# A change to a kernel

A Trainium2 kernel in raw Bass. Each change is traced through the code before it is run; then its result is given, and at the end why.

## The inputs

From the reference program:

~~~python
D_MODEL = 1024
BATCH = 1
SEQ = 256
DEPTH = 2
HEAD_DIM = 64
N_Q_A = 16
N_KV_A = 2
GROUP_A = N_Q_A // N_KV_A
WINDOW = 128
BLOCK = 128
N_H_B = 16
ROT_DIM = HEAD_DIM // 4
ROPE_THETA = 500000.0
D_FF = -(-8 * D_MODEL // (3 * 256)) * 256
N_MIXERS = 2
N_A = (DEPTH + 1) // 2
N_B = DEPTH // 2
QKV_A = (N_Q_A + 2 * N_KV_A) * HEAD_DIM
QKV_B = 3 * N_H_B * HEAD_DIM
EPS = 1e-6
DEPTH_2 = 1
D_MIX = D_MODEL
D_A = D_MIX // 2
D_B = D_MIX - D_A
N_HEADS_A = 8
HEAD_DIM_A = D_A // N_HEADS_A
N_GROUPS_B = 8
GROUP_DIM_B = D_B // N_GROUPS_B
CHUNK = 128
CONV_WIDTH = 31
D_IN = 2 * D_A + 2 * D_B
D_FF_2 = -(-8 * D_MODEL // (3 * 256)) * 256
N_MOD = 6
_drawn_inputs = setup_inputs
def setup_inputs(seed=0):
    out = dict(first_inputs(seed))
    for name, value in second_inputs(seed + 1).items():
        if name != "x":
            out[name + "_2"] = value
    return out
def setup_inputs(seed=0):
    import zlib
    import numpy as np
    out = dict(_drawn_inputs(seed))
    spreads = {}
    factors = {'ada_b': 3.793,
     'norm1_g': 4.121,
     'q_norm_a': 8.0,
     'k_norm_a': 8.0,
     'sinks_a': 6.178,
     'b_in_2': 6.057,
     'a_ln_g_2': 18.811,
     'a_ln_b_2': 43.473,
     'b_conv_b_2': 4.953,
     'b_gn_g_2': 7.866,
     'b_gn_b_2': 40.211,
     'out_norm_a_g_2': 3.547,
     'out_norm_b_g_2': 2.994,
     'a_spatial_b_2': 4.201,
     'norm2_g_2': 4.137,
     'ada_f_b_2': 2.717}
    for name, (base, spread) in spreads.items():
        noise = np.random.default_rng([zlib.crc32(name.encode()), seed]).standard_normal(out[name].shape)
        drawn = base * np.exp(spread * noise) if base else spread * noise
        out[name] = __import__('jax').numpy.asarray(drawn.astype(out[name].dtype))
    for name, factor in factors.items():
        out[name] = (out[name] * factor).astype(out[name].dtype)
    return out
~~~

## The kernel

This version passes the check below. Parts that the changes do not touch are left out, as marked.

~~~python
from contextlib import ExitStack
import numpy as np
import concourse.bass as bass
from concourse import mybir
F32 = mybir.dt.float32
F32R = mybir.dt.float32r
BF16 = mybir.dt.bfloat16
I32 = mybir.dt.int32
ALU = mybir.AluOpType
ACT = mybir.ActivationFunctionType
AX_X = mybir.AxisListType.X
P = 128
D = 1024
T = 256
KT = D // P
# ... lines 16 to 39 left out
U0 = starts(UNITS)
# ... lines 41 to 49 left out
QA_GROUPS = [[0], [1, 2, 3, 4], [5, 6, 7, 8]]
# ... lines 51 to 88 left out
    for base in (0, HD):
# ... lines 90 to 99 left out
    for base in (0, HD):
# ... lines 101 to 122 left out
def build(nc, a, out):
    ctx = ExitStack()
    with ctx:
        def sb(name, shape, dt=F32, stack=ctx):
            return stack.enter_context(nc.sbuf_tensor(name, shape, dt))
        def ps(name, shape):
            return ctx.enter_context(nc.psum_tensor(name, shape, F32))
        def sem(name):
            return ctx.enter_context(nc.semaphore(name))
        RAW = sb("RAW", [P, 4, 2048])
        WH = sb("WH", [P, 4, 2048], F32R)
        WL = sb("WL", [P, 4, 2048], F32R)
        ADA = sb("ADA", [P, 2, 4, 512])
        ACC = sb("ACC", [P, 2, 512])
        X = sb("X", [P, KT, T])
        XH = sb("XH", [P, KT, T], F32R)
        XL = sb("XL", [P, KT, T], F32R)
        TMP = sb("TMP", [P, KT, T])
        CONST = sb("CONST", [P, K_W])
        VC = sb("VC", [P, N_ROWS])
        MOD = sb("MOD", [P, 160])
        COND = sb("COND", [P, 2 * KT])
# ... lines 145 to 150 stand in the diff
        s1 = ExitStack()
        with s1:
            VROWS = sb("VROWS", [P, ROW_TILES, P], F32, s1)
            CROWS = sb("CROWS", [2 * KT, P], F32, s1)
            CTMP = sb("CTMP", [P, T_W], F32, s1)
            POSI = sb("POSI", [P, T], I32, s1)
            ANG = sb("ANG", [P, 4, T], F32, s1)
            COS = sb("COS", [P, T], F32, s1)
            SIN = sb("SIN", [P, T], F32, s1)
# ... lines 160 to 214 left out
        M = ps("M", [P, 8, T])
        AUX = ps("AUX", [P, 8, T])
# ... lines 217 to 223 left out
        def cc(i):
            return CONST[:, K0["cols"] + i:K0["cols"] + i + 1]
        def vc(name, i, n=1):
            return VC[:, COL[name] + i:COL[name] + i + n]
        def mod(layer, chunk, i, n=1):
            at = layer * 48 + chunk * 8 + i
            return MOD[:, at:at + n]
        IDENT, ROTM, BLK, ONES, TNEG, ONEG = (kc(n) for n in ("ident", "rot", "blk", "ones", "tneg", "oneg"))
        XTOK = TMP[:, :, :].rearrange("p (m a) t -> p m (a t)", m=2)
        landed = [sem(f"landed{i}") for i in range(4)]
        h_ready, l_ready, w_used, bank_done = sem("h_ready"), sem("l_ready"), sem("w_used"), sem("bank_done")
# ... lines 235 to 241 stand in the diff
        crows_in, const_in, early_rows_in, late_rows_in, x_in, pos_in, misc_in = (
            sem(n) for n in ("crows_in", "const_in", "early_rows_in", "late_rows_in", "x_in", "pos_in", "misc_in"))
        c_turned, cond_ready, rows_turned, vc_ready, x_turned = (sem(n) for n in ("c_turned", "cond_ready", "rows_turned", "vc_ready", "x_turned"))
        masks_ready, ang_v, ang_s, trig_ready, sink_ready, gain_ready = (
            sem(n) for n in ("masks_ready", "ang_v", "ang_s", "trig_ready", "sink_ready", "gain_ready"))
        qa_sq, qa_gain, qa_ssq, qa_std, qa_rs, qa_spread, qa_n, qa_rot, qa_c, qa_t2, qa_q, ks_t, ks_ready, v_turn, v_turned, va_ready = (
            sem(n) for n in ("qa_sq", "qa_gain", "qa_ssq", "qa_std", "qa_rs", "qa_spread", "qa_n", "qa_rot", "qa_c", "qa_t2", "qa_q", "ks_t", "ks_ready", "v_turn", "v_turned", "va_ready"))
        sa_s, sa_m, sa_mr, sa_nm, sa_d, sa_p, sa_e, sa_t, sa_r, sa_pn, sa_tr, sa_ptc, sa_o = (
            sem(n) for n in ("sa_s", "sa_m", "sa_mr", "sa_nm", "sa_d", "sa_p", "sa_e", "sa_t", "sa_r", "sa_pn", "sa_tr", "sa_ptc", "sa_o"))
        qb_ev, sb_z, sb_zp, sb_az, sb_ex, sb_ln, sb_sp, sb_e, sb_a, sb_o = (
            sem(n) for n in ("qb_ev", "sb_z", "sb_zp", "sb_az", "sb_ex", "sb_ln", "sb_sp", "sb_e", "sb_a", "sb_o"))
        mx_in, mx_tril, mx_wt_t, mx_wt, mx_pad, mx_sg, mx_y0, cv_c, dg_ready, dg_used, cv_ready, ug_ready = (
            sem(n) for n in ("mx_in", "mx_tril", "mx_wt_t", "mx_wt", "mx_pad", "mx_sg", "mx_y0", "cv_c", "dg_ready", "dg_used", "cv_ready", "ug_ready"))
        v_x, v_g, v_mu, v_c, v_s2, v_sd, v_rs, v_n, v_b = (sem(n) for n in ("v_x", "v_g", "v_mu", "v_c", "v_s2", "v_sd", "v_rs", "v_n", "v_b"))
        gn_mu, gn_c, gn_sq, gn_var, gn_std, gn_rs, gn_spread, gn_n, yb_ready = (
            sem(n) for n in ("gn_mu", "gn_c", "gn_sq", "gn_var", "gn_std", "gn_rs", "gn_spread", "gn_n", "yb_ready"))
        sp_done, ya_t, ya_ready = sem("sp_done"), sem("ya_t"), sem("ya_ready")
        on_sq, on_ssq, on_std, on_rs, on_spread, on_t = (sem(n) for n in ("on_sq", "on_ssq", "on_std", "on_rs", "on_spread", "on_t"))
        xo_ready, o_turned, o_copied, o_stored = (sem(n) for n in ("xo_ready", "o_turned", "o_copied", "o_stored"))
# ... lines 261 to 294 left out
        def _(sp):
# ... lines 296 to 298 left out
            def ada_load(src, col, b, i=0, halves=(0, 1)):
                if not isinstance(col, int):
                    col = sp.snap(col)
                for h in halves:
# ... lines 303 to 306 left out
                    sp.dma_start(ADA[:, h, :, :], src[:, 4 * h:4 * h + 4, bass.ds(col, 512)]).then_inc(a_landed[h], 16)
# ... lines 308 to 314 left out
            def load_square(base, k, src, col, half=None):
                unit_free(base, k)
                s, t0 = slot(base, k), 4 * (k % 2 if half is None else half)
                for q in range(2):
                    sp.dma_start(RAW[:, s, 1024 * q:1024 * q + 1024].rearrange("p (t n) -> p t n", t=2),
                                 src[:, t0 + 2 * q:t0 + 2 * q + 2, col:col + 512]).then_inc(landed[s], 16)
            def load_gate_up(layer, base, k, col, i=0):
# ... lines 322 to 324 left out
                sp.dma_start(view[:, :, 0:256], gate_src[layer][:, t0:t0 + 4, bass.ds(col, 256)]).then_inc(landed[s], 16)
                sp.dma_start(view[:, :, 256:512], up_src[layer][:, t0:t0 + 4, bass.ds(col, 256)]).then_inc(landed[s], 16)
# ... lines 327 to 333 left out
            def feed_forward(layer):
                base, (b0, steps) = U0[f"gu{layer}"], GU_BLOCKS[layer]
                def step(i, before, first):
                    b = b0 + before
                    for k in range(4):
                        load_gate_up(layer, base + 4 * before, k, i * 512 + (512 * before + 256 * (k // 2)), i)
                        if k % 2 == 1:
                            col = i * 512 + 512 * (first % 12 + b - first)
# ... lines 342 to 401 left out
                sp.dma_start(out[0, m * P:(m + 1) * P, :], OUT[:, m, :]).then_inc(o_stored, 16)
            sp.wait_ge(o_stored, 32)
        @block.gpsimd
        def _(pool):
            pool.wait_ge(x_in, 16)
            pool.dma_start(CTMP[:, :], a["temp"]).then_inc(misc_in, 16)
# ... lines 408 to 413 stand in the diff
            for e in range(2):
                pool.dma_start(BSB[HD * e:HD * e + HD, :, :],
                               a["a_spatial_b_2"][0].rearrange("(j e) t -> e j t", e=2)[e].partition_broadcast(HD)).then_inc(mx_in, 16)
# ... lines 417 to 422 stand in the diff
            act.dma_start(POSI[:, :], a["positions"][0].partition_broadcast(P)).then_inc(pos_in, 16)
            def high(base, k, i=0):
                s = slot(base, k)
                act.wait_ge(landed[s], landed_by(base, k, i))
                if base + k >= 4:
                    act.wait_ge(w_used, base + k - 3 + 4 * i)
                act.activation(WH[:, s, :], RAW[:, s, :], ACT.Copy).then_inc(h_ready, 1)
            def wait_tile(stage, group, n, last_unit):
                if n < 2:
                    act.wait_ge(bank_done, BD[stage] + group + 1)
                else:
                    act.wait_ge(w_used, last_unit + 1)
            def norm(n, before=None):
                act.preload_act_table(ACT.Sqrt)
                for j in range(KT):
                    act.wait_ge(x_ready, KT * n + j + 1)
                    act.activation(TMP[:, j, :], X[:, j, :], ACT.Square).then_inc(sq_ready, 1)
                act.wait_ge(ssq_ready, n + 1)
                act.activation(STD[:, :], AUX[:, 0, 0:2], ACT.Sqrt, bias=cc(C_EPS)).then_inc(std_ready, 1)
                if before is not None:
                    before()
                for j in range(KT):
                    act.wait_ge(t_ready, KT * n + j + 1)
                    shift = mod(n // 2, 3 * (n % 2), j)
                    if n == 6:
                        act.activation(XO[:, j, :], TMP[:, j, :], ACT.Identity, bias=shift).then_inc(xo_ready, 1)
                    else:
                        act.activation(XH[:, j, :], TMP[:, j, :], ACT.Identity, bias=shift).then_inc(hh_ready, 1)
            def feed_forward(layer):
                base, m0, td = U0[f"gu{layer}"], FT * layer, BD[f"gu{layer}"]
                def gates(i, g):
                    for n in range(2):
                        act.wait_ge(bank_done, i * 2 + td + g + 1)
                        act.activation(TMP[:, 2 * g + n, :], M[:, 4 * g + n, :], ACT.Silu).then_inc(silu_ready, 1)
                def product_highs(i, g):
                    for n in range(2):
                        act.wait_ge(midf_ready, i * 4 + m0 + 2 * g + n + 1)
                        act.activation(MHF[:, bass.ds((i * 4 + 2 * g + n) * T, T)], TMP[:, 4 + 2 * g + n, :], ACT.Copy).then_inc(midh_ready, 1)
# ... lines 461 to 491 left out
            act.activation(COND[:, :], AUX[:, 0, 0:2 * KT], ACT.Silu).then_inc(cond_ready, 1)
# ... lines 493 to 499 left out
            for j in range(KT):
                act.wait_ge(x_turned, j // 2 + 1)
                act.activation(X[:, j, :], M[:, j, :], ACT.Copy).then_inc(x_ready, 1)
# ... lines 503 to 508 left out
            def qa_take(i):
                if i == 0:
                    act.wait_ge(w_used, 1)
# ... lines 512 to 515 left out
                act.activation(QSQ[:, i % 2, :], M[:, QA_PRODUCT[i], :], ACT.Square).then_inc(qa_sq, 1)
# ... lines 517 to 521 left out
                act.activation(rows, M[:, QA_PRODUCT[i], :], ACT.Copy, scale=gain).then_inc(qa_gain, 1)
            def qa_roots(g):
                n = len(QA_GROUPS[g])
                act.wait_ge(qa_ssq, QA_GROUPS[g][-1] + 1)
                act.activation(QSTD[:, g, 0:4 * n], AUX[:, 2 * (g % 2), 0:4 * n], ACT.Sqrt, bias=cc(C_EPS)).then_inc(qa_std, 1)
            act.wait_ge(gain_ready, 1)
            qa_take(0)
            act.activation(VTURN[:, :], M[:, 1, :], ACT.Copy).then_inc(v_turn, 1)
            qa_roots(0)
            act.wait_ge(v_turned, 1)
            act.activation(VA[:, :, :], M[:, 1, :].rearrange("p (m d) -> p m d", m=2), ACT.Copy).then_inc(va_ready, 1)
# ... lines 533 to 536 left out
            act.activation(KS[:, :], AUX[:, 4, :], ACT.Copy).then_inc(ks_ready, 1)
# ... lines 538 to 568 left out
            for b in range(8):
# ... lines 570 to 579 left out
                act.activation(XH[:, b, :], AUX[:, 4, :], ACT.Copy).then_inc(hh_ready, 1)
# ... lines 581 to 584 left out
            def qb_copy(g):
# ... lines 586 to 591 left out
                else:
                    for m in range(2):
                        if m == 0:
                            act.wait_ge(bank_done, BD["qkv_b"] + g + 1)
                        else:
                            act.wait_ge(w_used, base + 2 * g + 2)
# ... lines 598 to 609 left out
            def sb_high(t):
                act.wait_ge(sb_o, 2 * t + 2)
                act.activation((OH if t < 4 else XH)[:, t, :], AUX[:, 0, :], ACT.Copy).then_inc(hh_ready, 1)
# ... lines 613 to 661 left out
            for j in range(4):
                wait_tile("w_in", 0, j, base + 1)
                act.activation(SG[:, j, :], M[:, j, :], ACT.Sigmoid, bias=vc("b_in_2", 12 + j)).then_inc(mx_sg, 1)
# ... lines 665 to 671 left out
            for j in range(4):
                act.wait_ge(gn_c, j + 1)
                act.activation(TMP[:, 4 + j, :], CV[:, j, :], ACT.Square).then_inc(gn_sq, 1)
            act.wait_ge(gn_var, 1)
            act.activation(GSTD[:, :], AUX[:, 5, 0:16], ACT.Sqrt, bias=cc(C_EPS)).then_inc(gn_std, 1)
# ... lines 677 to 691 left out
            for j in range(4):
                act.wait_ge(yb_ready, j + 1)
                act.activation(TMP[:, 4 + j, :], SG[:, j, :], ACT.Square).then_inc(on_sq, 1)
            for j in range(4):
                wait_tile("w_in", 3, j, base + 7)
                act.activation(UG[:, j, :], M[:, 4 + j, :], ACT.Gelu, bias=vc("b_in_2", j)).then_inc(ug_ready, 1)
            def out_norm(turn):
# ... lines 699 to 703 left out
                for j in range(4):
                    act.wait_ge(on_t, 4 * turn + j + 1)
                    act.activation(XH[:, 4 * q + j, :], TMP[:, 4 * q + j, :], ACT.Copy).then_inc(hh_ready, 1)
# ... lines 707 to 709 left out
            for j in range(4):
                act.wait_ge(ya_ready, j + 1)
                act.activation(TMP[:, j, :], UG[:, j, :], ACT.Square).then_inc(on_sq, 1)
# ... lines 713 to 719 left out
        def _(dve):
            GAINS = [("norm1_g", 0), ("norm2_g", 0), ("norm1_g", 8), ("norm2_g", 8), ("norm1_g_2", 0),
                     ("norm2_g_2", 0), ("norm_f_g", 0)]
            def low(base, k, i=0):
                s = slot(base, k)
                dve.wait_ge(h_ready, base + k + 1 + 4 * i)
                dve.tensor_tensor(WL[:, s, :], RAW[:, s, :], WH[:, s, :], ALU.subtract).then_inc(l_ready, 1)
            def ada_sum(b, second, i=0, rows=range(KT)):
                for kt in rows:
                    w = EARLY[b if b < len(EARLY) else 0][:, kt, :]
                    scale = COND[:, KT * second + kt:KT * second + kt + 1]
                    if b < len(EARLY):
                        if kt % 4 == 0:
                            dve.wait_ge(early_landed[b][kt // 4], 16)
                    elif kt % 4 == 0:
                        dve.wait_ge(a_landed[kt // 4], 16 * (b + 1 - len(EARLY)) + 16 * i)
# ... lines 736 to 742 left out
                    else:
                        dve.wait_ge(a_chain, 8 * b + kt + 8 * i)
                        dve.scalar_tensor_tensor(out=acc, in0=w, scalar=scale, in1=acc,
                                                 op0=ALU.mult, op1=ALU.add).then_inc(a_chain, 1)
            def ada_bias(b, i=0):
                dve.wait_ge(acc_red, b + 1 + i)
                at = bass.ds(i * 4 + 4 * b, 4)
                dve.tensor_tensor(MOD[:, at], ADP, VC[:, at], ALU.add).then_inc(mod_ready, 1)
            def wait_tile(stage, group, n, last_unit):
                if n < 2:
                    dve.wait_ge(bank_done, BD[stage] + group + 1)
                else:
                    dve.wait_ge(w_used, last_unit + 1)
            def add_tile(layer, chunk, j, mods):
                if j == 0:
                    dve.wait_ge(mod_ready, mods)
                dve.scalar_tensor_tensor(out=X[:, j, :], in0=M[:, j, :], scalar=mod(layer, chunk, j), in1=X[:, j, :],
                                         op0=ALU.mult, op1=ALU.add).then_inc(x_ready, 1)
            def norm(n):
                dve.wait_ge(mod_ready, MODS_BY_NORM[n])
                if n > 0:
                    dve.wait_ge(t_ready, KT * n)
                if n == 1:
                    dve.wait_ge(vc_ready, ROW_TILES)
                name, at = GAINS[n]
                dve.scalar_tensor_tensor(out=COEF[:, :], in0=mod(n // 2, 3 * (n % 2) + 1, 0, KT), scalar=1.0,
                                         in1=vc(name, at, KT), op0=ALU.add, op1=ALU.mult).then_inc(coef_ready, 1)
                dve.wait_ge(std_ready, n + 1)
                dve.reciprocal(RSTD[:, :], STD[:, :]).then_inc(rstd_ready, 1)
                dve.wait_ge(coef_ready, n + 1)
                dve.wait_ge(rstd_spread, n + 1)
                fill = 3 * (n // 2) + 2 * (n % 2)
                for j in range(KT + 2):
                    if j < KT:
                        dve.scalar_tensor_tensor(out=TMP[:, j, :], in0=X[:, j, :], scalar=COEF[:, j:j + 1], in1=AUX[:, 1, :],
                                                 op0=ALU.mult, op1=ALU.mult).then_inc(t_ready, 1)
                    if j >= 2 and n < 6:
                        q = j - 2
                        dve.wait_ge(hh_ready, KT * fill + q + 1)
                        dve.scalar_tensor_tensor(out=XL[:, q, :], in0=TMP[:, q, :], scalar=mod(n // 2, 3 * (n % 2), q),
                                                 in1=XH[:, q, :], op0=ALU.add, op1=ALU.subtract).then_inc(xin_ready, 1)
# ... lines 784 to 846 left out
            def add_down(layer):
                for j in range(KT):
                    if j < KT - 2:
                        dve.wait_ge(bank_done, BD[f"dn{layer}"] + j // 2 + 1)
                    else:
                        dve.wait_ge(w_used, U0[f"dn{layer}"] + 11)
                    add_tile(layer, 5, j, MODS_BY_DOWN[layer])
            def add_out(stage, layer, g):
                last = U0[stage] + (2 + g if stage == "wo_b" else 2 * g + 1)
                for n in range(4):
                    wait_tile(stage, g, n, last)
# ... lines 858 to 866 left out
            dve.tensor_scalar(A1, A0, float(1 / (2 * np.pi)), ROUND, ALU.mult, ALU.add).then_inc(ang_v, 1)
            dve.wait_ge(ang_v, 3)
            dve.tensor_scalar(A2, A1, -ROUND, None, ALU.add).then_inc(ang_v, 1)
            for q, part in enumerate(two_pi_parts()):
                dve.wait_ge(ang_v, 4 + q)
                src, dst = (A0, A1) if q % 2 == 0 else (A1, A0)
                dve.scalar_tensor_tensor(out=dst, in0=A2, scalar=-part, in1=src, op0=ALU.mult, op1=ALU.add).then_inc(ang_v, 1)
# ... lines 874 to 886 left out
            dve.tensor_scalar(COS[:, :], COS[:, :], cc(C_ROPE), cc(C_KEEP), ALU.mult, ALU.add).then_inc(trig_ready, 1)
# ... lines 888 to 896 left out
            def qa_keys():
                dve.wait_ge(qa_spread, 1)
                dve.tensor_tensor(QN[:, 0, :], QA[:, 8, :], M[:, 2, :], ALU.mult).then_inc(qa_n, 1)
            def qa_rope(i):
# ... lines 901 to 908 left out
                dve.tensor_tensor(QT2[:, i % 2, :], AUX[:, 4, :], SIN[:, :], ALU.mult).then_inc(qa_t2, 1)
            def qa_add(i):
                dve.wait_ge(qa_t2, i + 1)
                dve.tensor_tensor(QA[:, QA_ROWS[i], :], QA[:, QA_ROWS[i], :], QT2[:, i % 2, :], ALU.add).then_inc(qa_q, 1)
# ... lines 913 to 935 left out
            def sa_max(b):
# ... lines 937 to 958 left out
                dve.tensor_tensor(small(2), sink, small(1), ALU.add).then_inc(sa_d, 1)
            def sa_divide(b):
# ... lines 961 to 965 left out
                dve.tensor_tensor(SM[:, p, 4, :], RS_SUM[:, p, :], SM[:, p, 3, :], ALU.add).then_inc(sa_t, 1)
                dve.wait_ge(sa_t, b + 1)
                dve.reciprocal(SM[:, p, 5, :], SM[:, p, 4, :]).then_inc(sa_r, 1)
            def attn_low(fill, b):
                dve.wait_ge(hh_ready, KT * fill + b + 1)
                o = AUX[:, 4, :] if fill == 1 else AUX[:, 0, :]
                high_, low_ = (OH, OL) if fill == 4 and b < 4 else (XH, XL)
                dve.tensor_tensor(low_[:, b, :], o, high_[:, b, :], ALU.subtract).then_inc(xin_ready, 1)
# ... lines 974 to 1000 left out
            def sb_abs(h):
# ... lines 1002 to 1007 left out
                dve.scalar_tensor_tensor(out=AZ[:, h % 3, :], in0=ZP[:, h % 3, :], scalar=-2.0, in1=z,
                                         op0=ALU.mult, op1=ALU.add).then_inc(sb_az, 1)
            def sb_plus(h):
# ... lines 1011 to 1013 left out
                dve.tensor_tensor(SP[:, h % 3, :], ZP[:, h % 3, :], AZ[:, h % 3, :], ALU.add).then_inc(sb_sp, 1)
# ... lines 1015 to 1060 left out
            for j in range(4):
                dve.wait_ge(mx_sg, j + 1)
                wait_tile("w_in", 1, j, base + 3)
                dve.scalar_tensor_tensor(out=Y0[:, j, CONV - 1:], in0=M[:, 4 + j, :], scalar=vc("b_in_2", 8 + j), in1=SG[:, j, :],
                                         op0=ALU.add, op1=ALU.mult).then_inc(mx_y0, 1)
# ... lines 1066 to 1071 left out
            def taps(lo, hi):
                with dve.Fori(lo, hi) as k:
                    for j in range(4):
                        src, w = tap(k, j)
                        dve.wait_ge(cv_c, k * 4 + (j - 3 - 4 * PE_TAPS))
                        dve.scalar_tensor_tensor(out=CV[:, j, :], in0=src, scalar=w, in1=CV[:, j, :],
                                                 op0=ALU.mult, op1=ALU.add).then_inc(cv_c, 1)
            dve.wait_ge(mx_pad, 1)
            dve.wait_ge(mx_y0, 4)
            for j in range(4):
                src, w = tap(PE_TAPS, j)
                dve.tensor_scalar(CV[:, j, :], src, w, vc("b_conv_b_2", j), ALU.mult, ALU.add).then_inc(cv_c, 1)
            taps(PE_TAPS + 1, CONV)
            ada_sum(MIX_BLOCK, 1)
            for j in range(4):
                dve.wait_ge(dg_used, 4 * PE_TAPS - 2 + 2 * (j // 2))
                dve.wait_ge(cv_c, 4 * (CONV - PE_TAPS))
                dve.tensor_tensor(CV[:, j, :], CV[:, j, :], AUX[:, j, :], ALU.add).then_inc(cv_ready, 1)
            for j in range(4):
                dve.wait_ge(gn_mu, j // 2 + 1)
                dve.tensor_tensor(CV[:, j, :], CV[:, j, :], AUX[:, j, :], ALU.subtract).then_inc(gn_c, 1)
            low(U0["w_out"], 0)
            ada_bias(MIX_BLOCK)
            for m in range(2):
                if m == 0:
                    dve.wait_ge(bank_done, BD["w_in"] + 3)
                else:
                    dve.wait_ge(w_used, base + 6)
                dve.tensor_tensor(VX[:, m, :], MB[:, m, :], BV[:, :], ALU.add).then_inc(v_x, 1)
# ... lines 1101 to 1108 left out
            for j in range(4):
                dve.wait_ge(gn_spread, j // 2 + 1)
                dve.tensor_tensor(CV[:, j, :], CV[:, j, :], AUX[:, j, :], ALU.mult).then_inc(gn_n, 1)
# ... lines 1112 to 1118 left out
            for m in range(2):
                dve.wait_ge(v_n, m + 1)
                dve.tensor_tensor(VN[:, m, :], VN[:, m, :], LNB[:, :], ALU.add).then_inc(v_b, 1)
            low(U0["w_out"], 1)
            def out_norm(turn, rows, name):
# ... lines 1124 to 1130 left out
                for j in range(4):
                    dve.wait_ge(hh_ready, KT * 7 + 4 * turn + j + 1)
                    dve.tensor_tensor(XL[:, 4 * q + j, :], TMP[:, 4 * q + j, :], XH[:, 4 * q + j, :], ALU.subtract).then_inc(xin_ready, 1)
            out_norm(0, SG, "out_norm_b_g_2")
            low(U0["w_out"], 2)
            for j in range(4):
                dve.wait_ge(sp_done, j // 2 + 1)
                bias = BSB[:, j, :].unsqueeze(1).to_broadcast([P, 2, P])
                dve.tensor_tensor(TMP[:, j, :].rearrange("p (c t) -> p c t", c=2), AUX[:, j, :].rearrange("p (c t) -> p c t", c=2),
                                  bias, ALU.add).then_inc(ya_t, 1)
            for j in range(4):
                dve.wait_ge(ya_t, j + 1)
                dve.wait_ge(ug_ready, j + 1)
                dve.tensor_tensor(UG[:, j, :], TMP[:, j, :], UG[:, j, :], ALU.mult).then_inc(ya_ready, 1)
            low(U0["w_out"], 3)
            out_norm(1, UG, "out_norm_a_g_2")
            for n in range(4):
                if n < 2:
                    dve.wait_ge(bank_done, BD["w_out"] + 1)
                else:
                    dve.wait_ge(w_used, U0["w_out"] + 3)
# ... lines 1152 to 1154 left out
            norm(6)
        @block.tensor
        def _(pe):
            def three(out_ap, wh, wl, xh, xl, start, stop):
                pe.matmul(out_ap, wh, xh, start=start, stop=False, skip_group_check=True)
                pe.matmul(out_ap, wh, xl, start=False, stop=False, skip_group_check=True)
                return pe.matmul(out_ap, wl, xh, start=False, stop=stop, skip_group_check=True)
            def unit(base, k, i, taus, kts, x_of, first, last, by_rows=None, between=None):
# ... lines 1163 to 1174 stand in the diff
                    ends = last and q == len(kts) - 1
                    mm = three(M[:, tau, :], WH[:, s, cols], WL[:, s, cols], xh, xl,
                               first and q == 0 and tau % 2 == 0, ends)
                    if at == len(pairs) - 1:
                        mm.then_inc(w_used, 1)
                    elif ends and tau % 2 == 1:
                        mm.then_inc(bank_done, 1)
                    if between is not None and q == len(kts) - 1 and n < len(taus) - 1:
                        between[n]()
            def operand(kt):
                return XH[:, kt, :], XL[:, kt, :]
            def group(base, g, st, i=0, fill=None, middle=None, between=None):
                taus = [(4 * st + n, n * P) for n in range(4)]
                unit(base, 2 * g, i, taus, range(0, 4), operand, True, False, fill)
                if fill is not None:
                    pe.wait_ge(xin_ready, KT * fill + KT)
# ... lines 1191 to 1198 stand in the diff
                row = 2048 // len(kts)
                for m in range(2):
                    for q, kt in enumerate(kts):
                        rows = slice(m * P, m * P + P)
                        wh, wl = (w[:, s, q * row + col:q * row + col + width] for w in (WH, WL))
                        start = first and q == 0 and outs[m][1]
                        ends = last and q == len(kts) - 1
                        pe.matmul(outs[m][0], XH[:, kt, rows], wh, start=start, stop=False, skip_group_check=True)
                        pe.matmul(outs[m][0], XL[:, kt, rows], wh, start=False, stop=False, skip_group_check=True)
                        mm = pe.matmul(outs[m][0], XH[:, kt, rows], wl, start=False, stop=ends, skip_group_check=True)
                    if m == 1:
                        mm.then_inc(w_used, 1)
                    elif last and width == 512:
                        mm.then_inc(bank_done, 1)
            def ada_reduce(b, i=0):
                pe.wait_ge(a_chain, 8 * b + 8 + 8 * i)
                if b > 0:
                    pe.wait_ge(mod_ready, b + i)
                for j in range(4):
                    mm = pe.matmul(AUX[:, 6, j:j + 1], ACC[:, acc_slot(b), j * P:(j + 1) * P], cc(C_ONE), start=True, stop=True)
# ... lines 1219 to 1229 stand in the diff
                pe.wait_ge(rstd_ready, n + 1)
                spread(AUX[:, 1, :], RSTD, 0).then_inc(rstd_spread, 1)
            def token_means(sums, squares, columns, first, last):
                n = columns.shape[1]
                for m in range(2):
                    mm = pe.matmul(sums[:, n * m:n * m + n], squares[:, m * P:(m + 1) * P], columns,
                                   start=first and m == 0, stop=last, skip_group_check=True)
                return mm
            def spread(out_ap, columns, at, step=1):
                for m in range(2):
                    col = columns[:, at + step * m:at + step * m + 1]
                    mm = pe.matmul(out_ap[:, m * P:(m + 1) * P], col.to_broadcast([P, out_ap.shape[0]]), IDENT,
                                   start=True, stop=True, skip_group_check=True)
                return mm
# ... lines 1244 to 1250 stand in the diff
                with pe.Fori(1, 5) as i:
                    for g in range(2):
                        pe.wait_ge(midf_ready, i * 4 + m0 + 2 * g - 2)
                        group(base, g, g, i, middle=(lambda: ada_reduce(b0, i)) if g == 1 else None)
                pe.wait_ge(midf_ready, m0 + 18)
                group(base, 10, 0)
                base = U0[f"dn{layer}"]
                def hidden(kt):
                    return MH[:, kt, :], ML[:, kt, :]
# ... lines 1260 to 1266 left out
                down_unit(base, 0, hidden, [4, 5, 6, 7, 0, 1, 2, 3], m0 + 22, True, False)
                down_unit(base, 1, hidden, range(8), None, False, False)
                if 5 in steps:
                    ada_reduce(b0 + 5)
                pe.wait_ge(mid_ready, m0 + 22)
                b0 = DN_BLOCKS[layer]
                with pe.Fori(0, 2) as i:
                    for k in range(2, 6):
                        down_unit(base, k, hidden_at(i, k), range(8), None, False, False, i)
                        if k == 3 and b0 is not None:
# ... lines 1277 to 1286 stand in the diff
                    if set0_free is not None and n == 0:
                        pe.wait_ge(midf_ready, set0_free)
                    for q in range(2):
                        xh, xl = x_of(2 * k + q)
                        cols = slice(q * D + n * P, q * D + n * P + P)
                        mm = three(M[:, n, :], WH[:, s, cols], WL[:, s, cols], xh, xl, first and q == 0 and n % 2 == 0, False)
                    if at == KT - 1:
# ... lines 1294 to 1301 stand in the diff
            def turn_rows(tiles):
                for r in tiles:
                    n = ROWS_IN_TILE[r]
                    mm = pe.transpose(AUX[:, 2 + r // 2, (r % 2) * P:(r % 2) * P + n], VROWS[0:n, r, :], IDENT[0:n, 0:n])
                mm.then_inc(rows_turned, 1)
            pe.wait_ge(early_rows_in, 16 * row_dmas(EARLY_ROWS))
            turn_rows(EARLY_ROWS)
# ... lines 1309 to 1317 left out
            def qa_mean(i):
                g, first = [(g, t[0]) for g, t in enumerate(QA_GROUPS) if i in t][0]
# ... lines 1320 to 1325 left out
                token_means(AUX[:, 2 * (g % 2), at:at + 4], QSQ[:, i % 2, :], BLK[:, 0:P:HD], i == first, True).then_inc(qa_ssq, 1)
# ... lines 1327 to 1331 left out
            def qa_turn(i):
# ... lines 1333 to 1339 left out
                pe.matmul(AUX[:, 4, :], ROTM, QN[:, i % 4, :], start=True, stop=True).then_inc(qa_rot, 1)
            def swap_keys():
                pe.wait_ge(qa_q, 1)
                pe.matmul(AUX[:, 4, :], CTMP[:, T0["swap"]:T0["swap"] + P], QA[:, 8, :], start=True, stop=True).then_inc(ks_t, 1)
            pe.wait_ge(l_ready, base + 1)
            for kt in range(KT):
                pe.wait_ge(xin_ready, kt + 1)
                cols = slice(kt * 256, kt * 256 + P)
                three(M[:, 0, :], WH[:, 0, cols], WL[:, 0, cols], *operand(kt), kt == 0, kt == KT - 1)
                cols = slice(kt * 256 + P, kt * 256 + 2 * P)
                mm = three(M[:, 1, :], WH[:, 0, cols], WL[:, 0, cols], *operand(kt), False, kt == KT - 1)
            mm.then_inc(w_used, 1)
            pe.wait_ge(misc_in, 48)
            sets = [[(4 + n, n * P) for n in range(4)], [(n, n * P) for n in range(4)]]
# ... lines 1354 to 1362 left out
            unit(base, 2, 0, sets[0], range(4, 8), operand, False, True,
                 between=[spread_key_roots, lambda: qa_turn(0), lambda: None])
# ... lines 1365 to 1368 left out
            unit(base, 3, 0, sets[1], range(0, 4), operand, True, False,
                 between=[lambda: None, lambda: [qa_mean(i) for i in range(1, 5)], lambda: qa_turn(1)])
            ada_reduce(5)
            unit(base, 4, 0, sets[1], range(4, 8), operand, False, True,
                 between=[lambda: qa_turn(2), lambda: qa_turn(3), lambda: qa_turn(4)])
# ... lines 1374 to 1382 left out
            def sa_turn(b):
                for e in range(2):
# ... lines 1385 to 1387 left out
                    for blk in range(3):
                        cols = slice(blk * P, blk * P + P)
                        mm = pe.transpose(AB4[:, e, cols], PR[:, b % 2, e, cols], IDENT)
                    mm.then_inc(sa_tr, 1)
            def sa_rows(b):
                kv = slice(HD * (b // 4), HD * (b // 4) + HD)
                if b >= 1:
                    pe.wait_ge(xin_ready, KT + b)
# ... lines 1396 to 1411 left out
            for b in range(8):
                sa_turn(b)
                if b + 2 < 8:
                    sa_scores(b + 2)
                if b % 2 == 0 and b > 0:
                    ada_reduce(5 + b // 2)
# ... lines 1418 to 1424 stand in the diff
                t, rows = h // 2, slice(HD * (h % 2), HD * (h % 2) + HD)
                if h >= 2:
                    pe.wait_ge(sb_a, h - 1)
                bank = AB4[:, 1 + h % 2, :]
                pe.matmul(bank[:, 0:2 * P], KB[rows, t, 0:P], QB[rows, t, :], start=True, stop=False, skip_group_check=True)
                pe.matmul(bank[:, 2 * P:3 * P], KB[rows, t, P:2 * P], QB[rows, t, P:2 * P], start=False, stop=False, skip_group_check=True)
                pe.matmul(bank[:, 0:P], IDB[:, :], MASKB[:, :], start=False, stop=False, skip_group_check=True)
                pe.matmul(bank[:, 2 * P:3 * P], IDB[:, :], MASKB[:, :], start=False, stop=True, skip_group_check=True).then_inc(sb_z, 1)
            def sb_logs(h):
# ... lines 1434 to 1437 left out
                pe.matmul(bank[:, 2 * P:3 * P], TNEG, sp_[:, 2 * P:3 * P], start=False, stop=True, skip_group_check=True).then_inc(sb_e, 1)
            def sb_rows(h):
                t, e = h // 2, h % 2
                if t >= 1 and e == 0:
                    pe.wait_ge(xin_ready, KT * 4 + t)
# ... lines 1443 to 1446 left out
                pe.matmul(o[:, P:2 * P], VB[:, 1, v], AB[:, h % 2, 2 * P:3 * P], start=False, stop=True, skip_group_check=True).then_inc(sb_o, 1)
            def heads(kt):
                return (OH[:, kt, :], OL[:, kt, :]) if kt < 4 else operand(kt)
            def tiles_of(k, st, kts, tile, first, last):
# ... lines 1451 to 1453 left out
                for q, kt in enumerate(kts):
                    xh, xl = operand(kt)
                    cols = slice(q * 512 + tile * P, q * 512 + tile * P + P)
                    mm = three(M[:, 4 * st + tile, :], WH[:, s, cols], WL[:, s, cols], xh, xl,
                               first and q == 0 and tile % 2 == 0, last and q == 3)
                if tile == 3:
                    mm.then_inc(w_used, 1)
                elif last and tile == 1:
                    mm.then_inc(bank_done, 1)
            def rows_of(k, st, q, first):
# ... lines 1464 to 1466 left out
                pe.wait_ge(xin_ready, KT * 4 + q + 1)
                xh, xl = heads(q)
                for n in range(4):
                    cols = slice(q * 512 + n * P, q * 512 + n * P + P)
                    mm = three(M[:, 4 * st + n, :], WH[:, s, cols], WL[:, s, cols], xh, xl,
                               first and q == 0 and n % 2 == 0, False)
                if q == 3:
                    mm.then_inc(w_used, 1)
            def value_rows(k, st, kts, m, half, first, last):
# ... lines 1476 to 1486 left out
                if half == 1 and m == 1:
                    mm.then_inc(w_used, 1)
                elif half == 1 and last:
                    mm.then_inc(bank_done, 1)
            def project(c):
                k, at = 6 + c // 4, c % 4
                lower, kts = k % 2 == 0, range(4 * (k % 2), 4 * (k % 2) + 4)
                if c == 0:
                    pe.wait_ge(qb_ev, 8)
                if c == 8:
                    pe.wait_ge(qb_ev, 10)
                if c == 16:
                    pe.wait_ge(qb_ev, 14)
                if k < 10:
# ... lines 1501 to 1507 stand in the diff
            outs = [(MB[:, m, :], True) for m in range(2)]
            values(base, 4, range(0, 4), 0, 512, outs, True, False)
            pe.wait_ge(qb_ev, 8)
            sb_scores(0)
            values(base, 5, range(4, 8), 0, 512, outs, False, True)
            ada_reduce(21)
# ... lines 1514 to 1539 left out
                if h + 2 < 16:
                    if h == 6:
                        pe.wait_ge(qb_ev, 18)
                    sb_scores(h + 2)
                if h < 8:
                    project(c)
                    c += 1
# ... lines 1547 to 1556 stand in the diff
                mm = pe.transpose(AB4[:, h // 4, (h % 4) * P:(h % 4) * P + P], WSP[:, h, :], IDENT)
            mm.then_inc(mx_wt_t, 1)
            group(base, 1, 1)
            pe.wait_ge(mx_wt, 2)
            pe.wait_ge(mx_pad, 1)
            pe.wait_ge(mx_y0, 4)
            def two_taps(i, k0, first, last):
                for q in range(DIAGS):
# ... lines 1565 to 1567 left out
                    pe.matmul(AUX[:, j, :], WSP[:, q, :], rows, start=first and k == 0 and j % 2 == 0, stop=last and k == 1,
                              skip_group_check=True).then_inc(dg_used, 1)
# ... lines 1570 to 1587 left out
            taus = [(4 + n, n * P) for n in range(4)]
# ... lines 1589 to 1618 left out
                    out_spread(0)
            base = U0["w_out"]
            sets = [[(n, n * P) for n in range(4)], [(4 + n, n * P) for n in range(4)]]
            pe.wait_ge(xin_ready, KT * 7 + 4)
            unit(base, 0, 0, sets[0], range(4, 8), operand, True, False)
            out_norm(1)
            pe.wait_ge(ug_ready, 4)
# ... lines 1626 to 1634 stand in the diff
                        pe.wait_ge(xo_ready, j + 1)
                    mm = pe.transpose(M[:, 4 * m + j // 2, (j % 2) * P:(j % 2) * P + P], XO[:, j, m * P:(m + 1) * P], IDENT)
                    if j % 4 == 3:
                        mm.then_inc(o_turned, 1)
_INS = ["x", "c", "positions", "ada_w", "ada_b", "norm1_g", "norm2_g", "wqkv_a", "q_norm_a", "k_norm_a",
        "sinks_a", "wo_a", "wqkv_b", "wo_b", "w_gate", "w_up", "w_down", "c_2", "ada_w_2", "ada_b_2",
        "norm1_g_2", "w_in_2", "b_in_2", "a_ln_g_2", "a_ln_b_2", "a_spatial_w_2", "a_spatial_b_2",
# ... lines 1642 to 1658 left out
~~~

## The check

Each version is built for the chip and then run in the instruction-level simulator with its race detector on. The run must end, and the outputs must be finite and agree with the reference within bounds. A version can fail by a data race, a semaphore race, a deadlock, NaN or inf, wrong values, a read of memory that it has not written, or a refusal by the build. The simulator fills memory that was never written with NaN and refuses most reads of bytes that still belong to an earlier tile.

## Change 1, to the kernel above

~~~diff
--- before.py
+++ after.py
@@ -145,6 +145,7 @@
         COEF = sb("COEF", [P, KT])
         STD = sb("STD", [P, 2])
         RSTD = sb("RSTD", [P, 2])
+        SQS = sb("SQS", [P, T])
         IDB = sb("IDB", [P, P], BF16)
         MASKA = sb("MASKA", [P, 3 * P], BF16)
         MASKB = sb("MASKB", [P, P], BF16)
@@ -235,7 +236,7 @@
         a_landed = [sem(f"a_landed{i}") for i in range(2)]
         early_landed = [[sem(f"early_landed{i}_{h}") for h in range(2)] for i in range(len(EARLY))]
         a_chain, acc_red, mod_ready = sem("a_chain"), sem("acc_red"), sem("mod_ready")
-        x_ready, sq_ready, ssq_ready, std_ready = sem("x_ready"), sem("sq_ready"), sem("ssq_ready"), sem("std_ready")
+        x_ready, sq_ready, sq_sum, ssq_ready, std_ready = (sem(n) for n in ("x_ready", "sq_ready", "sq_sum", "ssq_ready", "std_ready"))
         rstd_ready, rstd_spread, coef_ready, t_ready = (sem(n) for n in ("rstd_ready", "rstd_spread", "coef_ready", "t_ready"))
         hh_ready, xin_ready = sem("hh_ready"), sem("xin_ready")
         silu_ready, midf_ready, midh_ready, mid_ready = (sem(n) for n in ("silu_ready", "midf_ready", "midh_ready", "mid_ready"))
@@ -408,6 +409,17 @@
             for h in range(2):
                 pool.dma_start(SINK[:, h, :], a["sinks_a"][0].partition_broadcast(P)).then_inc(misc_in, 16)
             load_rows(pool, LATE_ROWS, late_rows_in)
+            def square_sum(n):
+                if n >= 1:
+                    pool.wait_ge(ssq_ready, n)
+                pool.wait_ge(sq_ready, KT * n + 2)
+                pool.tensor_tensor(SQS[:, :], TMP[:, 0, :], TMP[:, 1, :], ALU.add).then_inc(sq_sum, 1)
+                for j in range(2, 4):
+                    pool.wait_ge(sq_ready, KT * n + j + 1)
+                    pool.wait_ge(sq_sum, 3 * n + j - 1)
+                    pool.tensor_tensor(SQS[:, :], SQS[:, :], TMP[:, j, :], ALU.add).then_inc(sq_sum, 1)
+            for n in range(4):
+                square_sum(n)
             pool.wait_ge(w_used, U0["w_in"])
             pool.dma_start(WSP[:, :, :], a["a_spatial_w_2"][0].rearrange("h t s -> t h s")).then_inc(mx_in, 16)
             pool.dma_start(TRIL[:, :], a["tril"]).then_inc(mx_in, 16)
@@ -417,6 +429,8 @@
             pool.dma_start(LNG[:, :], a["a_ln_g_2"][0].partition_broadcast(P)).then_inc(mx_in, 16)
             pool.dma_start(LNB[:, :], a["a_ln_b_2"][0].partition_broadcast(P)).then_inc(mx_in, 16)
             pool.dma_start(BV[:, :], a["b_in_2"][0, DA:2 * DA].partition_broadcast(P)).then_inc(mx_in, 16)
+            for n in range(4, 7):
+                square_sum(n)
         @block.scalar
         def _(act):
             act.dma_start(CONST[:, :], a["kept"]).then_inc(const_in, 16)
@@ -1163,12 +1177,23 @@
                 s = slot(base, k)
                 pe.wait_ge(l_ready, base + k + 1 + 4 * i)
                 width = 2048 // len(kts)
+                if by_rows is not None:
+                    for q, kt in enumerate(kts):
+                        xh, xl = x_of(kt)
+                        pe.wait_ge(hh_ready, KT * by_rows + kt + 1)
+                        for n, (tau, col) in enumerate(taus):
+                            cols = slice(q * width + col, q * width + col + P)
+                            pe.matmul(M[:, tau, :], WH[:, s, cols], xh, start=first and q == 0 and tau % 2 == 0, stop=False,
+                                      skip_group_check=True)
+                            pe.matmul(M[:, tau, :], WL[:, s, cols], xh, start=False, stop=False, skip_group_check=True)
+                        pe.wait_ge(xin_ready, KT * by_rows + kt + 1)
+                        for n, (tau, col) in enumerate(taus):
+                            cols = slice(q * width + col, q * width + col + P)
+                            mm = pe.matmul(M[:, tau, :], WH[:, s, cols], xl, start=False, stop=False, skip_group_check=True)
+                    mm.then_inc(w_used, 1)
+                    return
                 pairs = [(q, n) for n in range(len(taus)) for q in range(len(kts))]
-                if by_rows is not None:
-                    pairs = [(q, n) for q in range(len(kts)) for n in range(len(taus))]
                 for at, (q, n) in enumerate(pairs):
-                    if by_rows is not None and n == 0:
-                        pe.wait_ge(xin_ready, KT * by_rows + kts[q] + 1)
                     tau, col = taus[n]
                     xh, xl = x_of(kts[q])
                     cols = slice(q * width + col, q * width + col + P)
@@ -1191,8 +1216,6 @@
                 if middle is not None:
                     middle()
                 unit(base, 2 * g + 1, i, taus, range(4, 8), operand, False, True, between=between)
-            def early_means(n):
-                return [lambda: mean_square(n, 0), lambda: [mean_square(n, 1), mean_square(n, 2)], lambda: mean_square(n, 3)]
             def values(base, k, kts, col, width, outs, first, last):
                 s = slot(base, k)
                 pe.wait_ge(l_ready, base + k + 1)
@@ -1219,11 +1242,15 @@
                 mm.then_inc(acc_red, 1)
             def mean_square(n, j):
                 pe.wait_ge(sq_ready, KT * n + j + 1)
-                mm = token_means(AUX[:, 0, 0:2], TMP[:, j, :], ONES[:, 0:1], j == 0, j == KT - 1)
+                mm = token_means(AUX[:, 0, 0:2], TMP[:, j, :], ONES[:, 0:1], j == 4, j == KT - 1)
                 if j == KT - 1:
                     mm.then_inc(ssq_ready, 1)
-            def norm(n, done=0, blocks=()):
-                for j in range(done, KT):
+            def norm(n, blocks=()):
+                for j in range(4, 6):
+                    mean_square(n, j)
+                pe.wait_ge(sq_sum, 3 * n + 3)
+                token_means(AUX[:, 0, 0:2], SQS, ONES[:, 0:1], False, False)
+                for j in range(6, KT):
                     mean_square(n, j)
                 for b in blocks:
                     ada_reduce(b)
@@ -1244,7 +1271,7 @@
             def feed_forward(layer):
                 base, m0 = U0[f"gu{layer}"], FT * layer
                 b0, steps = GU_BLOCKS[layer]
-                norm(2 * layer + 1, 4)
+                norm(2 * layer + 1)
                 group(base, 0, 0, 0, 3 * layer + 2)
                 group(base, 1, 1)
                 ada_reduce(b0)
@@ -1277,10 +1304,8 @@
                             ada_reduce(b0, i * 2)
                         if k == 5 and b0 is not None:
                             ada_reduce(b0 + 1, i * 2)
-                n = 2 * layer + 2
-                down_unit(base, 10, hidden, range(8), None, False, True,
-                          between={4: [0], 5: [1], 6: [2, 3]}, norm_at=n)
-            def down_unit(base, k, x_of, order, set0_free, first, ending, i=0, between=None, norm_at=None):
+                down_unit(base, 10, hidden, range(8), None, False, True)
+            def down_unit(base, k, x_of, order, set0_free, first, ending, i=0):
                 s = slot(base, k)
                 pe.wait_ge(l_ready, base + k + 1 + 4 * i)
                 for at, n in enumerate(order):
@@ -1294,8 +1319,6 @@
                         mm.then_inc(w_used, 1)
                     elif ending and n % 2 == 1:
                         mm.then_inc(bank_done, 1)
-                    for j in (between or {}).get(n, []):
-                        mean_square(norm_at, j)
             pe.wait_ge(const_in, 16)
             pe.wait_ge(crows_in, 32)
             pe.transpose(AUX[:, 0, 0:2 * KT], CROWS[:, :], IDENT[0:2 * KT, 0:2 * KT]).then_inc(c_turned, 1)
@@ -1418,7 +1441,7 @@
                 sa_rows(b)
             ada_reduce(9)
             group(U0["wo_a"], 0, 0, 0, 1)
-            group(U0["wo_a"], 1, 1, middle=lambda: ada_reduce(10), between=early_means(1))
+            group(U0["wo_a"], 1, 1, middle=lambda: ada_reduce(10))
             feed_forward(0)
             base = U0["qkv_b"]
             def sb_scores(h):
@@ -1501,7 +1524,7 @@
                     tiles_of(k, 1 if k < 8 else 0, kts, at, lower, not lower)
                 else:
                     value_rows(k, 1, kts, at // 2, at % 2, lower, not lower)
-            norm(2, 4)
+            norm(2)
             group(base, 0, 0, 0, 3)
             group(base, 1, 1)
             pe.wait_ge(qb_ev, 4)
@@ -1547,10 +1570,10 @@
             sb_rows(15)
             last_rows = [[(4 * st + n, n * P) for n in range(4)] for st in range(2)]
             unit(U0["wo_b"], 2, 0, last_rows[0], range(4, 8), heads, False, True, by_rows=4)
-            unit(U0["wo_b"], 3, 0, last_rows[1], range(4, 8), heads, False, True, between=early_means(3))
+            unit(U0["wo_b"], 3, 0, last_rows[1], range(4, 8), heads, False, True)
             feed_forward(1)
             base = U0["w_in"]
-            norm(4, 4)
+            norm(4)
             group(base, 0, 0, 0, 6)
             pe.wait_ge(mx_tril, 1)
             for h in range(8):
@@ -1626,9 +1649,9 @@
             unit(base, 1, 0, sets[1], range(4, 8), operand, True, False, between=[lambda: out_spread(1), lambda: None, lambda: None])
             pe.wait_ge(xin_ready, KT * 8)
             unit(base, 2, 0, sets[0], range(0, 4), operand, False, True)
-            unit(base, 3, 0, sets[1], range(0, 4), operand, False, True, between=early_means(5))
+            unit(base, 3, 0, sets[1], range(0, 4), operand, False, True)
             feed_forward(2)
-            norm(6, 4)
+            norm(6)
             for m in range(2):
                 for j in range(KT):
                     if m == 0:
~~~

### Trace

1. Hunks, in order.
   - `SQS` [P,T] fp32 is added in SBUF (1 KiB per partition), with semaphore `sq_sum`.
   - Pool gains `square_sum(n)`: n = 0..3 before its `w_used` wait, n = 4..6 after its mixer DMAs. It reads TMP rows 0..3 and writes SQS.
   - PE `unit` gets a separate `by_rows` branch touching M, XH, XL, WH, WL, `hh_ready`, `xin_ready` and `w_used`.
   - `early_means` goes. `mean_square` now starts its sum at j == 4.
   - PE `norm` takes rows 4, 5, then SQS, then 6, 7 into `AUX[:, 0, 0:2]`.
   - `down_unit` loses its early means, and the callers of `norm`, `group` and `unit` lose the matching arguments.

2. Are the operands of the new Pool add legal? SQS and TMP are both SBUF fp32 and no PSUM is involved, so the Trainium skill's ban on GpSimd touching PSUM is not met. In `token_means`, SQS replaces an fp32 TMP row as the stationary operand, with shape [P,256] sliced as 0:128 and 128:256. Both are legal.

3. Who writes SQS before it is read? For n=0, Pool waits `sq_ready` 2 and adds rows 0 and 1, bringing `sq_sum` to 1. At j=2 it waits `sq_ready` 3 and `sq_sum` 1, giving 2; at j=3 it waits 4 and 2, giving 3. PE waits `sq_sum >= 3*0+3`. For n=3 the first add gives 10, j=2 waits 10, j=3 waits 11, and PE waits 12. For n=6 the last is 21 and PE waits 21. Each partial sum waits for its predecessor's completion.

4. Can Pool overwrite SQS while PE still reads it? Pool waits `ssq_ready >= n` before sum n. That increment sits on the j=7 matmul, issued after the SQS matmuls, and the Trainium skill's TensorE page states that MATMULs start and complete in program order. The reuse is ordered.

5. Can TMP rows 0..3 be overwritten under Pool? DVE writes them in `norm` after `rstd_spread`. The chain is Pool's third add, PE's `sq_sum` wait, `ssq_ready`, ACT's `STD`, `rstd_ready`, PE's spread, DVE. It includes the completed add, so this suspicion ends there.

6. Does the order of the means preserve accumulation? The m=0 matmul of j=4 has start=True and clears bank 0's bits. Its m=1 column then overwrites on a clear bit. Row 5, SQS, row 6 and row 7 add to both columns. The sum covers rows 4, 5, (0+1+2+3), 6, 7, all eight squares. No separate start for j=0 remains.

7. Is Pool placed so that it blocks nothing? Sums 0..3 precede the wait for `U0["w_in"]`; norm 3 belongs to `feed_forward(1)`, which PE issues before `w_in`. Sums 4..6 come after DMA issues that wait only for work before `w_in`. The printed order makes no cycle.

8. The `by_rows` branch on a fill from `group`: for kt=0 it waits `hh_ready` 8*fill+1, multiplies WH and WL by XH for four taus, then waits `xin_ready` 8*fill+1 and adds WH by XL. Start is True for tau even at q=0, so each bank is cleared once, on its first write; tau 1 overwrites on clear bits. kt=3 ends with `w_used` on the last matmul. `group` passes last=False here, so the old code gave no `bank_done` either. Counts agree.

9. Is there a `by_rows` caller with last=True? Yes: `unit(U0["wo_b"], 2, 0, last_rows[0], range(4, 8), heads, False, True, by_rows=4)`, with taus 0..3. In the old loop q=3, n=1 gave `ends` True and tau 1 odd, so `elif ends and tau % 2 == 1: mm.then_inc(bank_done, 1)` fired once; n=3 was last and gave `w_used`. The new branch never reads `last`: it has only `mm.then_inc(w_used, 1)` and `return`. One `bank_done` is lost.

10. Who waits for it? With B = `BD["wo_b"]`, the passing stage delivers B+1 from unit 2 and B+2 from unit 3. DVE `add_out` uses `wait_tile(stage, g, n, last)`, which for n<2 waits `bank_done >= BD[stage] + group + 1`, and `last` uses `2 + g` for `wo_b`, matching units 2 and 3. BD's definition is left out, but the diff does not alter it.

11. After the change: unit 2 leaves `bank_done` at B. Unit 3 does not use `by_rows`; its taus are 4..7 and at n=1 tau 5 gives B+1. Group 0's wait, B+1, is met late by unit 3. Group 1, tile n=0, waits B+2.

12. Can a later increment supply B+2? After unit 3 PE enters `feed_forward(1)`, first `norm(3)`. `mean_square(3, 4)` waits `sq_ready >= 8*3+5 = 29`. ACT's Square for j=4 waits `x_ready >= 29`. That x tile comes from the DVE's group 1, n=0, through `add_tile`, which stands behind the B+2 wait. PE's next `bank_done` belongs to `group(base, 0, ...)` after the norm. Only PE increments `bank_done` in the printed code. PE waits for ACT, ACT for DVE, DVE for PE: a closed cycle.

13. Could an earlier fault show first? The branch also never passes stop=True, but these matmuls use `skip_group_check=True` and the M reads are behind `bank_done` or `w_used`. Group 0's reads follow completed unit 2 matmuls, since unit 3's increment comes later in PE order. No earlier unordered access was found.

14. Weighing: SQS and the means hold together. The dropped `bank_done` at `wo_b` unit 2 occurs on every schedule and stalls the second residual half before norm 3. The forecast is a hang there.

Verdict before the run: it deadlocks (chance of passing: 3 in 100).

### Result

The version deadlocked.

~~~text
DeadlockException: Deadlock detected!
simulate(): machine quiescent with 56 timeline(s) still parked — deadlock:
  core 0 I-10448: parked on SemWait { wait: SyncWait { sync_type: semaphore, id: 118, ant_name: Some("a_chain"), wait_mode: sem_ge_reg, wait_value: None, wait_reg: Some("SP_tmp_448") }, receive_overhead_ns: 0 }
  core 0 I-1748: parked on SemWait { wait: SyncWait { sync_type: semaphore, id: 121, ant_name: Some("x_ready"), wait_mode: sem_ge_imm, wait_value: Some(29), wait_reg: None }, receive_overhead_ns: 8 }
  core 0 I-3695: parked on SemWait { wait: SyncWait { sync_type: semaphore, id: 107, ant_name: Some("bank_done"), wait_mode: sem_ge_imm, wait_value: Some(26), wait_reg: None }, receive_overhead_ns: 7 }
[cut]
~~~

## Trying a fix

Steps 9 to 12 hold. The excerpt, cut and naming no engine, fits them: `x_ready` 29 is ACT's Square for norm 3, and `bank_done` 26 is likely the DVE's B+2. The `by_rows` branch must again supply the increment for `wo_b` unit 2.

~~~diff
--- before.py
+++ after.py
@@ -1191,4 +1191,6 @@
                             cols = slice(q * width + col, q * width + col + P)
                             mm = pe.matmul(M[:, tau, :], WH[:, s, cols], xl, start=False, stop=False, skip_group_check=True)
+                            if last and q == len(kts) - 1 and tau % 2 == 1 and n < len(taus) - 1:
+                                mm.then_inc(bank_done, 1)
                     mm.then_inc(w_used, 1)
                     return
~~~

At q=3, n=1 the XL product is the last write to taus 0 and 1, so `bank_done` becomes B+1 with that bank complete; unit 3 then gives B+2. `group` passes last=False and gains no extra count, and n=3 still carries only `w_used`. The missing stop=True is no new form: `down_unit` ends without it too. The remaining risk is a fault after norm 3, in the later Pool sums, which the hang hid; the printed waits order them, so a pass is likely. Chance of passing: 90 in 100.

The patched version passed the check.

The pass confirms that the one added `bank_done` increment lets the run end with agreeing values, later Pool sums included; the patched version was not run on a chip. It cures the fault, adds no wait, and keeps the new branch for `wo_b` unit 2. The reading of 26 as B+2 rests on the left-out `BD`. The excerpt is not quite without an engine's name: its `a_chain` line shows the register `SP_tmp_448`; the `x_ready` and `bank_done` lines name none. The `n < len(taus) - 1` guard was not tested alone. No other printed place lacks the increment.

## Why change 1 failed

The rule comes from the code: each printed call of `unit` with last=True must give one `bank_done`, when the first two of its four tiles are complete. Before the change, `elif ends and tau % 2 == 1` supplied it for row-major and tile-major pairs alike. A chip would stall too, since no printed engine supplies the increment (not run).

The trace in hindsight. The forecast was right, by the real cause. Step 9 decided it, by running the `by_rows` branch on the one printed call with last=True; steps 10 to 12 closed the cycle. Step 10 rested on the left-out definition of `BD`, which the message fits. Step 7 rested partly on other engines' lines, some of which are left out. The patched version keeps the `square_sum` chain, the new means and the whole `by_rows` branch, so its pass supports steps 3 to 6 and 8 in the simulator; on a chip they were not run. It also leaves stop=True out of that branch, as step 13 noted, and passes.

To carry over. When a fast path with an early return is added to a shared helper, list every caller with its flags and count each semaphore increment of the old path against the new one, including the caller that ends a stage.
